# A change to a kernel

A Trainium2 kernel in raw Bass. Each change is traced through the code before it is run; then its result is given, and at the end why.

## The inputs

From the reference program:

~~~python
D_MODEL = 2048
BATCH = 1
SEQ = 256
DEPTH = 1
D_MIX = D_MODEL
D_POOL = D_MIX // 4
D_HYENA = 3 * D_MIX // 8
D_GMLP = D_MIX - D_POOL - D_HYENA
POOL_WINDOWS = (2, 4, 8, 16)
N_POOL_GROUPS = len(POOL_WINDOWS)
POOL_GROUP_DIM = D_POOL // N_POOL_GROUPS
HYENA_GROUP_DIM = 128
N_HYENA_GROUPS = D_HYENA // HYENA_GROUP_DIM
FILTER_BANDS = 16
FILTER_EMB = 1 + 2 * FILTER_BANDS
FILTER_HIDDEN = 64
DECAY_TARGET = 1e-2
FAST_DECAY_PCT = 0.3
SLOW_DECAY_PCT = 1.5
CHUNK = 128
GMLP_HEAD_DIM = 128
N_GMLP_HEADS = D_GMLP // GMLP_HEAD_DIM
D_IN_PROJ = D_POOL + 3 * D_HYENA + 2 * D_GMLP
D_FF = 5632
CONV_WIDTH = 3
RMS_EPS = 1e-6
LN_EPS = 1e-5
CHUNK_2 = 64
N_MEM = 256
NORM_EPS = 1e-6
NEG_INF = -1e30
A_HEADS = 8
A_HEAD_DIM = 128
A_WIDTH = A_HEADS * A_HEAD_DIM
A_LEFT_CHUNKS = 8
A_BAND = (A_LEFT_CHUNKS + 1) * CHUNK_2
REL_CLIP = 128
B_HEADS = 16
B_HEAD_DIM = 64
B_WIDTH = B_HEADS * B_HEAD_DIM
DECAY_LORA = 64
ICLR_LORA = 64
GN_EPS = 64e-5
C_HEADS = 4
C_HEAD_DIM = 256
def setup_inputs(seed=0):
    out = dict(first_inputs(seed))
    for name, value in second_inputs(seed + 1).items():
        if name != "x":
            out[name + "_2"] = value
    return out
def setup_inputs(seed=0):
    import zlib
    import numpy as np
    out = dict(_drawn_inputs(seed))
    spreads = {}
    factors = {'pool_b': 5.084,
     'hy_short_b': 6.621,
     'hy_filt_freq1': 8.0,
     'hy_filt_freq2': 8.0,
     'gm_ln_g': 2.891,
     'gm_ln_b': 7.042,
     'ffn_conv_b': 4.235,
     'a_q_g_2': 8.0,
     'a_k_g_2': 8.0,
     'b_mu_w_2': 64.0,
     'b_k_k_2': 64.0,
     'b_k_a_2': 12.271,
     'b_ln_b_2': 22.113,
     'mem_norm_g_2': 8.0,
     'c_q_g_2': 8.0,
     'c_k_g_2': 8.0,
     'a_rel_bias_2': 8.0,
     'b_w2_2': 5.691,
     'b_ln_w_2': 4.678}
    for name, (base, spread) in spreads.items():
        noise = np.random.default_rng([zlib.crc32(name.encode()), seed]).standard_normal(out[name].shape)
        drawn = base * np.exp(spread * noise) if base else spread * noise
        out[name] = jnp.asarray(drawn.astype(out[name].dtype))
    for name, factor in factors.items():
        out[name] = (out[name] * factor).astype(out[name].dtype)
    return out
~~~

## The kernel

This version passes the check below. Parts that the changes do not touch are left out, as marked.

~~~python
from contextlib import ExitStack, contextmanager
from itertools import count
import numpy as np
import concourse.bass as bass
from concourse import mybir
ALU = mybir.AluOpType
ACT = mybir.ActivationFunctionType
F32 = mybir.dt.float32
F32R = mybir.dt.float32r
AX_X = mybir.AxisListType.X
P = 128
T = 256
D = 2048
KT = D // P
HY = 6
D_HY = HY * P
FF_TILES = 5632 // P
FF_HALF = FF_TILES // 2
CHUNK = 64
NCH = T // CHUNK
# ... lines 21 to 29 left out
RING = 4
UK = 4
# ... lines 32 to 34 left out
U_UP = FF_HALF * 4
U_DOWN = 4 * 11
# ... lines 37 to 75 left out
def hyena_tables():
# ... lines 77 to 83 left out
    tt = np.linspace(0.0, 1.0, T, dtype=f32)[:, None]
# ... lines 85 to 88 left out
    lo = np.log(1e-2)
    deltas = np.linspace(lo / 1.5, lo / 0.3, D_HY, dtype=f32)
# ... lines 91 to 93 left out
    for g, win in enumerate((2, 4, 8, 16)):
# ... lines 95 to 99 left out
MEM_SPLIT = ((), (), (0, 1), (2, 3))
class Counts:
    def __init__(self, eng):
        self.eng = eng
        self.base = {}
        self.extra = {}
    def next(self, key, by=1):
        self.extra[key] = self.extra.get(key, 0) + by
        return self.now(key)
    def now(self, key):
        return self.base.get(key, 0) + self.extra.get(key, 0)
    @contextmanager
    def loop(self, n, per):
        base, extra = self.base, self.extra
        keys = set(base) | set(extra) | set(per)
        before = {k: base.get(k, 0) + extra.get(k, 0) for k in keys}
        self.base, self.extra = {}, {}
        with self.eng.Fori(0, n) as i:
            for k in keys:
                self.base[k] = before[k] + i * per[k] if k in per else before[k]
            yield i
            moved = {k: v for k, v in self.extra.items() if v}
            assert moved == per, f"one iteration moves {moved}"
        self.base = base
        self.extra = {k: extra.get(k, 0) + n * per.get(k, 0) for k in keys}
def build(nc, a):
    out_ap = a["out"]
    with ExitStack() as ctx:
        def sb(name, shape, dt=F32):
# ... lines 129 to 141 stand in the diff
        arena_at = (arena_at + 31) // 32 * 32
        usable = nc.sbuf_usable_end - arena_at
        placed = {}
        def place(name, shape, at, dt=F32):
            size = 4 * int(np.prod(shape[1:]))
            assert at + size <= usable, (name, at + size, usable)
            placed[name] = at + size
# ... lines 149 to 156 stand in the diff
        x0 = place("x0", [P, HY, T], 32 * K)
        z1 = place("z1", [P, HY, T], 38 * K)
        zv = place("zv", [P, HY, T], 44 * K)
# ... lines 160 to 182 left out
        pool_x = place("pool_x", [P, 4, PW], 50 * K)
        pool_a = place("pool_a", [P, 4, PW], 50 * K + 4352)
        pool_b = place("pool_b", [P, 4, PW], 50 * K + 2 * 4352)
# ... lines 186 to 193 stand in the diff
        root2 = place("root2", [P, T], 70 * K)
        root3 = place("root3", [P, T], 71 * K)
        sq2 = place("sq2", [P, 2, T], 96 * K)
        acc_x = place("acc_x", [P, 2, T], 98 * K)
        acc_g = place("acc_g", [P, 2, T], 100 * K)
        gains = place("gains", [P, 2, KT], 102 * K)
# ... lines 200 to 211 left out
        for n, w in (("pr", 257), ("pk", 257), ("pv", 257), ("t0", 256), ("r", 256), ("k0", 256), ("v", 256),
                     ("k2", 256), ("kk", 256), ("sq", 256), ("rk", 256), ("bz", 256), ("ep", 260), ("en", 256),
# ... lines 214 to 222 left out
        S = place("S", [P, 2, P], at)
# ... lines 224 to 238 left out
        memx = place("memx", [P, KT, T], 40 * K)
        mh_hi = place("mh_hi", [P, KT, T], 56 * K, F32R)
        mh_lo = place("mh_lo", [P, KT, T], 72 * K, F32R)
        scratch3 = place("scratch3", [P, KT, T], 88 * K)
# ... lines 243 to 248 left out
        cpair = place("cpair", [P, 2, T], 88 * K)
        cp = place("cp", [P, 2, T], 90 * K)
        msq = place("msq", [P, 2, T], 92 * K)
# ... lines 252 to 265 stand in the diff
        unit_used = sem("unit_used")
        bank_read = [sem(f"bank_read{i}") for i in range(4)]
        psum_for_dve = sem("psum_for_dve")
        psum_for_act = sem("psum_for_act")
        dve_for_pe = sem("dve_for_pe")
# ... lines 271 to 293 left out
        hidden_ready = sem("hidden_ready")
        head_written = sem("head_written")
# ... lines 296 to 301 stand in the diff
            return par[:, bass.ds(COL[name] + i, 1)]
        def con_(name):
            s, n = CC[name]
            return con[:, s:s + n]
        def b4(bank):
            return banks[bank][:, :].rearrange("p (c t) -> p c t", c=4)
# ... lines 308 to 310 left out
        block = ctx.enter_context(nc.Block())
        @block.gpsimd
        def _(pool):
            for dst, src in ((feat[:, :], "feat"), (fw1[:, :], "fw1"), (fw2[:, :], "fw2")):
                pool.dma_start(dst, a[src]).then_inc(filt_in, 16)
            pool.wait_ge(landed[1], 16)
            for dst, src in ((fw3[:, :], "fw3"), (decay[:, :, :], "decay"), (dft[:, :, :, :], "dft")):
                pool.dma_start(dst, a[src]).then_inc(tables_in, 16)
            pool.wait_ge(free_early, 1)
            for dst, src in ((ws[:, :, :], "ws"), (pw[:, :, :], "pw"), (bs[:, :], "bs")):
                pool.dma_start(dst, a[src]).then_inc(mixer_in, 16)
# ... lines 322 to 333 left out
        def _(pe):
            n = Counts(pe)
            slots = count()
            def mm(out, lhsT, rhs, start=True, stop=True):
                return pe.matmul(out, lhsT, rhs, start=start, stop=stop, skip_group_check=True)
            def unit(bank, k0, hi, lo, first, last, tiles=2, fresh=True):
                slot = next(slots) % RING
                pe.wait_ge(split_done, n.next("split"))
                o = p2(bank)
                for kk in range(UK):
                    for t in range(tiles):
                        wh = w_hi[slot][:, kk, t * P:(t + 1) * P]
                        wl = w_lo[slot][:, kk, t * P:(t + 1) * P]
                        rh, rl = hi[:, k0 + kk, :], lo[:, k0 + kk, :]
                        mm(o[:, t, :], wh, rh, first and kk == 0 and t == 0, False)
# ... lines 349 to 354 stand in the diff
                n.next(("fill", bank))
                for u in range(units):
                    if arriving:
                        from_dve()
                    if ready:
                        pe.wait_ge(ready[0], ready[1][u])
                    unit(bank, k0 + UK * u, hi, lo, u == 0, u == units - 1, tiles)
            def from_dve(k=1):
                pe.wait_ge(dve_for_pe, n.next("dve", k))
            def from_act(k=1):
                pe.wait_ge(act_for_pe, n.next("act", k))
            def norm_sums(*accs, k=2):
                from_dve()
                for i, src in enumerate(accs):
# ... lines 369 to 373 left out
            group(0, h_hi, h_lo, filled=False, arriving=True)
            pe.wait_ge(filt_in, 3 * 16)
            mm(banks[3][0:64, 0:T], fw1[:, :], feat[:, :]).then_inc(psum_for_dve, 1)
            group(1, h_hi, h_lo, filled=False)
            from_act()
            mm(banks[3][0:64, 0:T], fw2[:, :], fh[3][:, :]).then_inc(psum_for_dve, 1)
            group(0, h_hi, h_lo)
# ... lines 381 to 388 left out
            group(1, h_hi, h_lo)
            from_dve(4)
            from_dve()
            for q, (tab, src) in enumerate(((0, f_sum), (1, f_bwd))):
# ... lines 393 to 402 left out
            for p in range(4, 9):
                group(p % 2, h_hi, h_lo)
            group(1, h_hi, h_lo)
# ... lines 406 to 413 left out
            group(0, h_hi, h_lo)
            group(1, h_hi, h_lo)
            from_act(4)
            for i, (f, c) in enumerate(((0, 0), (0, 1), (1, 0), (1, 1))):
# ... lines 418 to 425 left out
            group(0, h_hi, h_lo)
            from_dve(3)
            for j in range(HY):
                o = banks[3 + j // 2][:, (j % 2) * T:(j % 2 + 1) * T]
                for i, (src, tab, k) in enumerate(((k_re, 2, 0), (k_re, 2, 1), (k_im, 3, 0), (k_im, 3, 1))):
# ... lines 431 to 437 left out
            group(1, h_hi, h_lo)
# ... lines 439 to 442 left out
            group(0, h_hi, h_lo)
# ... lines 444 to 451 left out
            group(1, h_hi, h_lo)
# ... lines 453 to 462 left out
            for g in range(4):
                m = mm(banks[6 + g // 2][:, (g % 2) * T:(g % 2 + 1) * T], pw[:, g, :], pool_d[:, g, :])
# ... lines 465 to 473 stand in the diff
            n.next(("fill", 3))
            with n.loop(2, {("fill", 0): 13, ("fill", 1): 13, ("fill", 2): 2, ("fill", 3): 2,
                            "split": U_UP + U_DOWN, "hidden": FF_HALF}):
                with n.loop(FF_HALF // 2, {("fill", 0): 1, ("fill", 1): 1, "split": 8}):
                    for b in (1, 0):
                        group(b, h_hi, h_lo, ready=(dve_for_pe, quarters) if b else None)
                for q in range(4):
                    pair = (1, 0) if q % 2 else (2, 3)
                    for b in pair:
                        pe.wait_ge(bank_read[b], n.now(("fill", b)))
                        n.next(("fill", b))
                    for u in range(11):
                        slot = next(slots) % RING
                        if q == 0:
                            pe.wait_ge(hidden_ready, n.next("hidden", 2))
                        pe.wait_ge(split_done, n.next("split"))
                        wh4 = w_hi[slot][:, :, :].rearrange("p k n -> p (k n)").rearrange("p (k n) -> p k n", k=2)
# ... lines 491 to 502 stand in the diff
            ident = con_("ident")
            def per_chunk(bank, lhs, rhs):
                o = b4(bank)
# ... lines 506 to 508 left out
            def turned(bank, src):
                o = b4(bank)
# ... lines 511 to 514 left out
            def part(k, half=None, hi=h_hi, lo=h_lo, banks_of=(0, 1, 0, 1)):
                bank = banks_of[k // 4]
                if half != 1:
                    if k % 4 == 0:
                        pe.wait_ge(bank_read[bank], n.now(("fill", bank)))
                        n.next(("fill", bank))
                    pe.wait_ge(split_done, n.next("split"))
                    part_slot.append(next(slots) % RING)
                slot = part_slot[-1]
                o = p2(bank)
                for kk in {None: range(4), 0: range(2), 1: range(2, 4)}[half]:
                    for t in range(2):
                        wh = w_hi[slot][:, kk, t * P:(t + 1) * P]
                        wl = w_lo[slot][:, kk, t * P:(t + 1) * P]
                        rh, rl = hi[:, (k % 4) * UK + kk, :], lo[:, (k % 4) * UK + kk, :]
                        mm(o[:, t, :], wh, rh, k % 4 == 0 and kk == 0 and t == 0, False)
                        mm(o[:, t, :], wh, rl, False, False)
                        m = mm(o[:, t, :], wl, rh, False, k % 4 == 3 and kk == 3 and t == 1)
                if half != 0:
                    m.then_inc(unit_used, 1)
# ... lines 535 to 544 left out
            def late(units):
# ... lines 546 to 548 left out
                both = small["a_rt"][:, :].rearrange("p (c t) -> p c t", c=NCH)
                per_chunk(3, b_, both).then_inc(psum_for_dve, 1)
                per_chunk(4, a_, b_).then_inc(psum_for_dve, 1)
                per_chunk(5, k_, both).then_inc(psum_for_dve, 1)
# ... lines 553 to 698 left out
            for j in range(4):
# ... lines 700 to 705 left out
                else:
                    pe.wait_ge(bank_read[(j - 1) % 2], n.now(("fill", (j - 1) % 2)))
# ... lines 708 to 731 left out
            pe.wait_ge(bank_read[1], n.now(("fill", 1)))
# ... lines 733 to 746 left out
            with n.loop(4, {("fill", 0): 6, ("fill", 1): 6, "split": 36}):
                for j in range(2):
                    for m3 in range(3):
                        group(0, h_hi, h_lo)
# ... lines 751 to 759 stand in the diff
                cs = slice(4 * c, 4 * c + 4)
                sp.dma_start(x[:, cs, :], a["xT"][:, cs, :]).then_inc(x_in[c], 16)
            sp.dma_start(par[:, :], a["par"]).then_inc(tab_in, 16)
            sp.dma_start(con[:, :], a["con"]).then_inc(tab_in, 16)
            for s in range(RING):
                sp.dma_start(raw[s][:, :, :], a["units"][s].rearrange("p (k n) -> p k n", k=UK))\
                    .then_inc(landed[s], 16)
            with sp.Fori(1, UNITS // RING) as i:
                for s in range(RING):
                    sp.wait_ge(split_done, i * RING + (s - RING + 1))
                    sp.dma_start(raw[s][:, :, :], a["units"][i * RING + s].rearrange("p (k n) -> p k n", k=UK))\
                        .then_inc(landed[s], 16)
            for j in range(8):
                sp.wait_ge(bank_read[j % 2], final_fill[j % 2] + j // 2 + 1)
                sp.dma_start(out_ap[:, 2 * j:2 * j + 2, :], obuf[:, 2 * j:2 * j + 2, :]).then_inc(stored, 16)
            sp.wait_ge(stored, 16 * 8)
        @block.scalar
        def _(act):
            n = Counts(act)
            slots = count()
# ... lines 780 to 783 left out
            def split():
                slot = next(slots) % RING
                u = n.next("unit")
                act.wait_ge(landed[slot], n.next(("landed", slot), 16))
                if not isinstance(u, int) or u > RING:
                    act.wait_ge(unit_used, u - RING)
                copy(w_hi[slot][:, :, :], raw[slot][:, :, :]).then_inc(hi_done, 1)
            def split4(k=4):
                for _ in range(k):
                    split()
            def group_done():
                act.wait_ge(unit_used, n.now("unit") - RING)
# ... lines 796 to 808 left out
            def root_of_mean(dst, src):
                psum()
                to_dve(act.activation(dst, src, ACT.Sqrt, bias=con_("eps6"), scale=1.0 / D))
            def high_halves(f, hi, with_units=False, quarters=range(4)):
                for c in quarters:
                    if with_units:
                        split()
                    cs = slice(4 * c, 4 * c + 4)
                    from_dve()
                    to_dve(copy(hi[:, cs, :], f[:, cs, :]))
# ... lines 819 to 823 left out
            def hyena(p):
                dst = (x0, z1, zv)[p // 3]
# ... lines 826 to 854 left out
            def gelu(p):
                dst = gv if p < 12 else gu
# ... lines 857 to 859 left out
                act.activation(dst[:, j:j + 2, :], p2(p % 2), ACT.Gelu_apprx_tanh).then_inc(bank_read[p % 2], 1)
# ... lines 861 to 874 left out
            act.activation(gv[:, 4:6, :], p2(1), ACT.Gelu_apprx_tanh).then_inc(bank_read[1], 1)
            split4()
            gelu(12)
            act.wait_ge(bank_read[0], n.now(("fill", 0)))
# ... lines 879 to 883 left out
            def pool_in(p, b):
                group_done()
                n.next(("fill", b))
                copy(pool_x[:, 2 * (p - 13):2 * (p - 13) + 2, 8:8 + T], p2(b)).then_inc(bank_read[b], 1)
# ... lines 888 to 905 left out
            with n.loop(4, {("landed", s): 32 for s in range(RING)} | {"unit": 8}):
                split4(8)
            for b in (0, 1):
                n.next(("fill", b), 4)
                act.wait_ge(bank_read[b], n.now(("fill", b)))
            act.activation(spare[:, 0:1], con_("eps6"), ACT.Sqrt)
            root_of_mean(root2[:, :], banks[2][:, 0:T])
            high_halves(scratch2, h_hi)
            def land(k):
                return {("landed", s): 16 * k // RING for s in range(RING)}
            with n.loop(2, land(U_UP + U_DOWN) | {"unit": U_UP + U_DOWN, "dve": 2 * FF_HALF,
                                                  ("fill", 0): 13, ("fill", 1): 13}) as half:
                with n.loop(FF_HALF // 2, land(8) | {"unit": 8, "dve": 4, ("fill", 0): 1, ("fill", 1): 1}) as j:
                    for q, b in enumerate((1, 0)):
                        base = half * (8 * FF_HALF) + j * 16 + 8 * q
                        o = conv_o[:, q, :, :]
                        split4()
                        group_done()
                        n.next(("fill", b))
                        for s in range(2):
                            m = act.activation(o[:, s, :], p2(b)[:, s, :], ACT.Identity,
                                               bias=col("ffn", base + (4 * s + 3)),
                                               scale=col("ffn", base + (4 * s + 1)))
                        to_dve(m)
                        from_dve()
                        to_dve(act.activation(o[:, 0, :], o[:, 0, :], ACT.Silu))
                        from_dve()
                        to_dve(copy(m_hi[:, j * 2 + q, :], conv_m[:, q, :]))
# ... lines 934 to 942 left out
            high_halves(scratch2, h_hi)
# ... lines 944 to 946 left out
            copy(lx[:, 1:257], p2(1)[:, 0, :]).then_inc(bank_read[1], 1)
# ... lines 948 to 951 left out
            def keep(name, bank):
                psum()
                to_pe(copy(flat(bd[name]), banks[bank][:, :]))
            ep4 = small["ep"][:, :].rearrange("p (c t) -> p c t", c=NCH)
            def heads(k, g):
                split()
# ... lines 958 to 960 left out
                if k == 3:
                    copy(small["pr"][:, 1:257], p2(0)[:, 0, :])
                    copy(small["pk"][:, 1:257], p2(0)[:, 1, :]).then_inc(bank_read[0], 1)
                if k == 7:
                    act.wait_ge(keys_ready, n.next("keys"))
                    copy(small["pv"][:, 1:257], p2(1)[:, 0, :])
                    to_dve(act.activation(small["k0"][:, :], p2(1)[:, 1, :], ACT.Tanh, scale=0.5))
# ... lines 968 to 970 left out
                if k == 11:
                    act.activation(qr[:, :, :], p2(0), ACT.Square).then_inc(qk_squared, 1)
                    copy(qk[:, :, :], p2(0)).then_inc(bank_read[0], 1)
# ... lines 974 to 985 left out
                if k == 15:
                    to_pe(copy(avf[:, :], p2(1)[:, 0, :]))
                    to_dve(act.activation(az[:, :], p2(1)[:, 1, :], ACT.Tanh, scale=0.5))
            def queries(k):
                split()
                if k % 4 == 3:
# ... lines 992 to 994 left out
                    copy(cqs[:, 2 * h:2 * h + 2, :], p2(b)).then_inc(bank_read[b], 1)
# ... lines 996 to 1057 left out
            def query_squares(h):
                act.wait_ge(bank_read[h % 2], n.now(("fill", h % 2)))
                to_pe(act.activation(csq[:, :, :], cqs[:, 2 * h:2 * h + 2, :], ACT.Square))
            query_squares(0)
            for h in range(HEADS_C):
# ... lines 1063 to 1080 left out
                act.activation(czs[:, 2 * h:2 * h + 2, :], p2(h % 2), ACT.Silu).then_inc(bank_read[h % 2], 1)
# ... lines 1082 to 1085 left out
            for j in range(4):
# ... lines 1087 to 1094 left out
                copy(cpair[:, :, :], p2(j % 2)).then_inc(bank_read[j % 2], 1)
            for j in range(4):
# ... lines 1097 to 1113 left out
                copy(cpair[:, :, :], p2(j % 2)).then_inc(bank_read[j % 2], 1)
# ... lines 1115 to 1121 left out
            with n.loop(4, land(36) | {"unit": 36, "dve": 2, ("fill", 0): 6, ("fill", 1): 6}) as i:
                for j in range(2):
                    for m3 in range(3):
                        split4()
                        group_done()
                        act.wait_ge(bank_read[1], n.now(("fill", 1)))
                        n.next(("fill", 0))
                        act.activation(gate[:, :, :], p2(0), ACT.Tanh, scale=0.5).then_inc(bank_read[0], 1)
# ... lines 1130 to 1136 left out
        def _(dve):
            n = Counts(dve)
            slots = count()
            def split():
                slot = next(slots) % RING
                dve.wait_ge(hi_done, n.next("unit"))
                dve.tensor_tensor(w_lo[slot][:, :, :], raw[slot][:, :, :], w_hi[slot][:, :, :].bitcast(F32),
                                  ALU.subtract).then_inc(split_done, 1)
# ... lines 1145 to 1147 left out
            def group_done():
                dve.wait_ge(unit_used, n.now("unit") - RING)
# ... lines 1150 to 1153 left out
            def step(ins):
                ins.then_inc(dve_step, 1)
                n.next("step")
            def settle():
                dve.wait_ge(dve_step, n.now("step"))
            def to_pe(ins):
                ins.then_inc(dve_for_pe, 1)
                n.next("to_pe")
            def settle_pe():
                dve.wait_ge(dve_for_pe, n.now("to_pe"))
            def to_act(ins):
                ins.then_inc(dve_for_act, 1)
                n.next("to_act")
            def settle_act():
                dve.wait_ge(dve_for_act, n.now("to_act"))
            def read(ins, b):
                ins.then_inc(bank_read[b], 1)
            def own_bank(b):
                dve.wait_ge(bank_read[b], n.now(("fill", b)))
            def tt(out, x_, y_, op):
                return dve.tensor_tensor(out, x_, y_, op)
# ... lines 1175 to 1179 left out
            def low(lo, f, hi):
                return tt(lo, f, hi.bitcast(F32), ALU.subtract)
            def sum_quarter(c, sq, dst):
                from_act()
                if c == 1:
                    step(tt(dst[:, :, :], sq[:, 0:4, :], sq[:, 4:8, :], ALU.add))
                elif c:
                    step(tt(dst[:, :, :], dst[:, :, :], sq[:, 4 * c:4 * c + 4, :], ALU.add))
                settle()
                if c == 3:
                    to_pe(tt(dst[:, 0:2, :], dst[:, 0:2, :], dst[:, 2:4, :], ALU.add))
            def normalised(src, gain, f, hi, lo, rt, with_units=False, quarters=range(4)):
                def scaled(c):
                    for t in range(4 * c, 4 * c + 4):
                        m = stt(f[:, t, :], src[:, t, :], gain(t), rt[:, :], ALU.mult, ALU.mult)
                    to_act(m)
                scaled(quarters[0])
                for c in quarters:
                    if c < quarters[-1]:
                        scaled(c + 1)
                    if with_units:
                        split()
                    cs = slice(4 * c, 4 * c + 4)
                    from_act()
                    to_pe(low(lo[:, cs, :], f[:, cs, :], hi[:, cs, :]))
# ... lines 1205 to 1208 left out
            def running(tile, first, last=False, gained=False):
                xs = x[:, bass.ds(tile, 2), :]
                dst = acc_x if first else sq2
                step(tt(dst[:, :, :], xs, xs, ALU.mult))
                settle()
                if not first:
                    (to_pe if last and not gained else step)(tt(acc_x[:, :, :], acc_x[:, :, :], sq2[:, :, :], ALU.add))
                if gained:
                    for s in range(2):
                        g2 = gains[:, 0, bass.ds(tile + s, 1)]
                        if first:
# ... lines 1220 to 1223 left out
                settle()
            for c in range(4):
                sum_quarter(c, scratch, acc)
            dve.wait_ge(tab_in, 32)
            inverted(root)
            normalised(x, lambda t: col("norm_mix", t), scratch, h_hi, h_lo, root, with_units=True)
            def taps(dst, b, w0, w2):
                o = p2(b)
                for s in range(2):
                    step(stt(dst[s][:, 1:T], o[:, s, 0:T - 1], w0[s], dst[s][:, 1:T], ALU.mult, ALU.add))
                settle()
                return [lambda s=s: stt(dst[s][:, 0:T - 1], o[:, s, 1:T], w2[s], dst[s][:, 0:T - 1], ALU.mult,
                                        ALU.add) for s in range(2)]
            def hyena(p):
                dst = (x0, z1, zv)[p // 3]
                j = 2 * (p % 3)
                b = p % 2
                from_act()
                n.next(("fill", b))
                last = taps([dst[:, j + s, :] for s in range(2)], b, [col("hy_w", 2 * p + s) for s in range(2)],
                            [col("hy_w", 36 + 2 * p + s) for s in range(2)])
                step(last[0]())
                read(last[1](), b)
            def sine(b_, fr):
                u, k, r = fh[0][:, :], fh[1][:, :], fh[2][:, :]
                psum()
                step(ts(u, banks[3][0:64, 0:T], col(b_)[0:64, :], col(fr)[0:64, :], ALU.add, ALU.mult))
# ... lines 1251 to 1259 left out
                to_act(ts(r, r, PI_CUT, -PI_CUT, ALU.min, ALU.max))
# ... lines 1261 to 1269 left out
            for c in range(2):
                for q in range(4):
                    psum()
                    dst = f_fwd if q < 2 else f_bwd
                    qs = slice((q % 2) * 384, (q % 2 + 1) * 384)
                    to_pe(tt(dst[:, c, qs], banks[3 + q][:, 0:384], decay[:, c, qs], ALU.mult))
# ... lines 1276 to 1291 left out
            for i, (f, c) in enumerate(((0, 0), (0, 1), (1, 0), (1, 1))):
# ... lines 1293 to 1333 left out
            to_act(m)
# ... lines 1335 to 1342 left out
            for j in range(HY):
                m = ts(gv[:, j, :], gv[:, j, :], col("gm_g", j), col("gm_b", j), ALU.mult, ALU.add)
# ... lines 1345 to 1366 left out
            def gated(k, last=None):
                s = 2 * (k % 2)
                to_act(tt(y_part[:, s:s + 2, :], gu[:, 2 * k:2 * k + 2, :],
                          banks[3 + k][:, :].rearrange("p (s t) -> p s t", s=2), ALU.mult))
                settle_act()
                y_low(10 + 2 * k, 2, s, last)
# ... lines 1373 to 1379 left out
            for g in range(4):
                m = ts(y_part[:, g, :], banks[6 + g // 2][:, (g % 2) * T:(g % 2 + 1) * T], col("pool_b", g),
                       col("pool_scale", g), ALU.add, ALU.mult)
            to_act(m)
            settle_act()
            y_low(0, 4, 0, last=True)
# ... lines 1386 to 1389 left out
            gated(2, last=True)
            def residual(tile, b, out=None):
                group_done()
# ... lines 1393 to 1405 stand in the diff
                    own_bank(b)
                    running(i * 4 + 2 * q, False)
            to_pe(dve.memset(lx[:, 0:1], 0.0))
            inverted(root2)
            normalised(x, lambda t: col("norm_ffn", t), scratch2, h_hi, h_lo, root2)
            for b in (2, 3):
# ... lines 1412 to 1418 stand in the diff
                    for q, b in enumerate((1, 0)):
                        base = half * (8 * FF_HALF) + j * 16 + 8 * q
                        o = conv_o[:, q, :, :]
                        split4()
                        from_act()
                        n.next(("fill", b))
                        last = taps([o[:, s, :] for s in range(2)], b, [col("ffn", base + 4 * s) for s in range(2)],
                                    [col("ffn", base + (4 * s + 2)) for s in range(2)])
                        to_act(last[0]())
                        read(last[1](), b)
                        from_act()
                        own_bank(b)
                        to_act(tt(conv_m[:, q, :], o[:, 0, :], o[:, 1, :], ALU.mult))
                        settle_act()
                        from_act()
                        low(m_lo[:, j * 2 + q, :], conv_m[:, q, :], m_hi[:, j * 2 + q, :])\
                            .then_inc(hidden_ready, 1)
                for q in range(4):
# ... lines 1437 to 1445 stand in the diff
            to_pe(dve.memset(lx[:, 0:1], 0.0))
            dve.memset(stat[:, 0:1], 0.0).then_inc(free_lora, 1)
# ... lines 1448 to 1450 left out
            to_act(tt(root3[:, :], root3[:, :], banks[2][:, T:2 * T], ALU.add))
            settle_act()
            inverted(root3)
            normalised(x, lambda t: gains[:, 1, t:t + 1], scratch2, h_hi, h_lo, root3)
# ... lines 1455 to 1460 left out
            to_act(stt(lt[:, :], lt[:, :], col("mu_wa"), lx[:, 1:T + 1], ALU.mult, ALU.add))
# ... lines 1462 to 1467 left out
            def residual_normed(ts_):
                for t in ts_:
                    step(stt(x[:, t, :], x[:, t, :], col("norm_final", t), root2[:, :], ALU.mult, ALU.mult))
            a4, b4_ = (t[:, :, :].rearrange("p g (c t) -> p (g c) t", t=CHUNK) for t in (cum, ping))
            def prefix(k):
                src, dst = ((a4, b4_), (b4_, a4))[k % 2]
                s = 1 << k
                step(tt(dst[:, :, s:CHUNK], src[:, :, s:CHUNK], src[:, :, 0:CHUNK - s], ALU.add))
                step(dve.tensor_copy(dst[:, :, 0:s], src[:, :, 0:s]))
# ... lines 1477 to 1484 left out
            def heads(k, g):
                rw = lambda c: col("rwkv", g * RW_COLS + c)
                icl_g = icl[:, bass.ds(g, 1), :].rearrange("p o t -> p (o t)")
                split()
                if k % 4 == 3:
                    n.next(("fill", (k // 4) % 2))
                if k == 6:
                    own_bank(0)
                    prev, now = shift("pr")
                    step(tt(sm["t0"][:, :], prev, now, ALU.subtract))
# ... lines 1495 to 1497 left out
                    step(stt(sm["r"][:, :], sm["t0"][:, :], rw(MU_R), now, ALU.mult, ALU.add))
                    step(stt(sm["k0"][:, :], sm["k2"][:, :], rw(MU_K), nowk, ALU.mult, ALU.add))
                    settle()
                    step(ts(sm["kk"][:, :], sm["k0"][:, :], rw(K_K)))
                    step(ts(sm["t0"][:, :], icl_g, 1.0, rw(K_A), ALU.subtract, ALU.mult))
                    settle()
                    step(tt(sm["sq"][:, :], sm["kk"][:, :], sm["kk"][:, :], ALU.mult))
# ... lines 1505 to 1509 left out
                if k == 8:
                    from_act()
                    prev, now = shift("pv")
# ... lines 1513 to 1528 left out
                if k == 13:
                    dve.wait_ge(sums_read, n.now("sums"))
# ... lines 1531 to 1550 left out
            def late(units, g):
# ... lines 1552 to 1583 left out
                dve.wait_ge(bias_used, n.now("bias") + 1)
# ... lines 1585 to 1629 left out
                dve.wait_ge(bank_read[1], n.now(("fill", 1)))
# ... lines 1631 to 1675 left out
            for h in range(HEADS_C):
# ... lines 1677 to 1691 left out
                if h >= 2:
                    normalised(memx, lambda t: col("mem_g", t), scratch3, mh_hi, mh_lo, memroot,
                               quarters=MEM_SPLIT[h])
                n.next(("fill", h % 2))
            def keys(j):
# ... lines 1697 to 1699 left out
                for s in range(2):
                    m = stt(mk[:, 2 * j + s, :], cpair[:, s, :], col("ck_g", s), mroot[:, :], ALU.mult, ALU.mult)
                    (step, to_act)[s](m)
            for j in range(4):
                split()
# ... lines 1705 to 1709 left out
            for j in range(4):
                split()
# ... lines 1712 to 1715 left out
                split()
# ... lines 1717 to 1720 left out
                to_act(ts(cstat[:, 2:4], cstat[:, 0:2], -1.0 / 16))
# ... lines 1722 to 1735 left out
            for c in range(6):
                from_act()
                cs = slice(4 * c, 4 * c + 4)
                m = low(ya_lo[:, cs, :], yall[:, cs, :], ya_hi[:, cs, :])
            to_pe(m)
            settle_pe()
            with n.loop(4, {"unit": 36, "act": 2, "to_act": 2, "step": 2, ("fill", 0): 6, ("fill", 1): 6,
                            "merged": 2}) as i:
                for j in range(2):
                    for m3 in range(3):
# ... lines 1746 to 1751 left out
                        dst = mtmp if m3 else macc
                        read(stt(dst[:, :, :], gate[:, :, :], 1.0, p2(1), ALU.add, ALU.mult), 1)
                        own_bank(1)
                        if m3:
                            (to_act if m3 == 2 else step)(tt(macc[:, :, :], macc[:, :, :], mtmp[:, :, :], ALU.add))
                            settle()
                    settle_act()
                    from_act()
                    hi = mg_hi[:, bass.ds(i * 4 + 2 * j, 2), :].bitcast(F32)
# ... lines 1761 to 1774 stand in the diff
          "inv": (P, 4, T), "lora": (P, 1024), "bias": (HEADS_A, P, 384)}
def lay_out(v):
    def tiles(vec):
        return np.ascontiguousarray(vec.reshape(-1, P).T)
    def units(w, cols):
        w = w[:, cols].reshape(-1, UK, P, len(cols) // UN, UN)
        return w.transpose(3, 0, 2, 1, 4).reshape(-1, P, UK * UN)
    def cols_of(tile_list):
        return np.concatenate([np.arange(t * P, (t + 1) * P) for t in tile_list])
    def down(w, half):
        w = w[half * FF_HALF * P:(half + 1) * FF_HALF * P].reshape(11, 2, P, 4, 512)
        return w.transpose(3, 0, 2, 1, 4).reshape(-1, P, UK * UN)
# ... lines 1787 to 1790 left out
    for half in range(2):
        ts_ = [t for j in range(half * FF_HALF, (half + 1) * FF_HALF) for t in (j, FF_TILES + j)]
        parts += [units(up, cols_of(ts_)), down(v["ffn_w_down"][0], half)]
    w2 = v["w_in_2"][0]
    AQ, AK, AV, AZ, BR, BK_, BV, BZ = (8 * i for i in range(8))
    lora = np.zeros((D, UN), np.float32)
    lora[:, 0:P] = w2[:, 64 * P:65 * P]
    parts.append(units(lora, np.arange(UN)))
    loop = [t for g in range(8) for t in (BR + g, BK_ + g, BV + g, BZ + g, AQ + g, AK + g, AV + g, AZ + g)]
    parts.append(units(w2, cols_of(loop)))
    CQ, GA = 65, 81
    parts.append(units(w2, cols_of(range(CQ, CQ + 16))))
    parts.append(units(v["w_mem_kv_2"][0], np.arange(D)))
    ups = [v[n][0] for n in ("w_up_a_2", "w_up_b_2", "w_up_c_2")]
    for j in range(8):
        for m in range(3):
            t = GA + 16 * m + 2 * j
            parts.append(units(w2, cols_of([t, t + 1])))
# ... lines 1809 to 1814 left out
    put("norm_mix", tiles(v["norm_mix"][0]))
    put("pool_b", tiles(v["pool_b"][0]))
    put("pool_scale", tiles(v["pool_scale"][0]))
    for k in range(3):
        put("hy_w", tiles(v["hy_short_w"][0][k]), 18 * k)
    put("hy_b", tiles(v["hy_short_b"][0]))
    put("hy_skip", tiles(v["hy_skip"][0]))
    put("gm_g", tiles(v["gm_ln_g"][0]))
    put("gm_b", tiles(v["gm_ln_b"][0]))
    put("norm_ffn", tiles(v["norm_ffn"][0]))
    ffn = np.stack([tiles(t) for t in (*v["ffn_conv_w"][0], v["ffn_conv_b"][0])], axis=-1)
    ffn = ffn.reshape(P, 2, FF_TILES, 4).transpose(0, 2, 1, 3).reshape(P, -1)
    put("ffn", ffn)
    put("norm_final", tiles(v["norm_final"]))
    put("norm_g", tiles(v["norm_g_2"][0]))
    put("mem_g", tiles(v["mem_norm_g_2"][0]))
# ... lines 1831 to 1836 left out
    put("w0", tiles(v["b_w0_2"][0]))
# ... lines 1838 to 1873 left out
~~~

## The check

Each version is built for the chip and then run in the instruction-level simulator with its race detector on. The run must end, and the outputs must be finite and agree with the reference within bounds. A version can fail by a data race, a semaphore race, a deadlock, NaN or inf, wrong values, a read of memory that it has not written, or a refusal by the build. The simulator fills memory that was never written with NaN and refuses most reads of bytes that still belong to an earlier tile.

## Change 1, to the kernel above

~~~diff
--- before.py
+++ after.py
@@ -129,13 +129,14 @@
             return ctx.enter_context(nc.sbuf_tensor(name, shape, dt))
         def sem(name):
             return ctx.enter_context(nc.semaphore(name))
-        banks = [ctx.enter_context(nc.psum_tensor(f"bank{i}", [P, 512], F32)) for i in range(8)]
+        wide = [ctx.enter_context(nc.psum_tensor(f"wide{i}", [P, 2, 2 * T], F32)) for i in range(4)]
+        banks = [wide[i // 2][:, i % 2, :] for i in range(8)]
         raw = [sb(f"raw{i}", [P, UK, UN]) for i in range(RING)]
         w_hi = [sb(f"w_hi{i}", [P, UK, UN], F32R) for i in range(RING)]
         w_lo = [sb(f"w_lo{i}", [P, UK, UN], F32R) for i in range(RING)]
         x = sb("x", [P, KT, T])
-        h_hi = sb("h_hi", [P, KT, T], F32R)
-        h_lo = sb("h_lo", [P, KT, T], F32R)
+        h_both = sb("h_both", [P, 2, KT, T], F32R)
+        h_hi, h_lo = h_both[:, 0], h_both[:, 1]
         par = sb("par", [P, NPAR])
         con = sb("con", [P, NCONST])
         arena_at = nc.sbuf_base
@@ -149,8 +150,8 @@
             return nc.alloc_sbuf_tensor_at(name, shape, dt, offset=arena_at + at)
         K = 1024
         spare = place("spare", [P, 8], 105 * K)
-        y_hi = place("y_hi", [P, KT, T], 0, F32R)
-        y_lo = place("y_lo", [P, KT, T], 16 * K, F32R)
+        y_both = place("y_both", [P, 2, KT, T], 0, F32R)
+        y_hi, y_lo = y_both[:, 0], y_both[:, 1]
         scratch = place("scratch", [P, KT, T], 0)
         root = place("root", [P, T], 103 * K)
         acc = place("acc", [P, 4, T], 99 * K)
@@ -186,8 +187,8 @@
         inv = place("inv", [P, 4, T], 64 * K)
         pool_d = place("pool_d", [P, 4, T], 32 * K)
         y_part = place("y_part", [P, 4, T], 88 * K)
-        m_hi = place("m_hi", [P, FF_HALF, T], 0, F32R)
-        m_lo = place("m_lo", [P, FF_HALF, T], 22 * K, F32R)
+        m_both = place("m_both", [P, 2, FF_HALF, T], 0, F32R)
+        m_hi, m_lo = m_both[:, 0], m_both[:, 1]
         scratch2 = place("scratch2", [P, KT, T], 46 * K)
         conv_o = place("conv_o", [P, 2, 2, T], 62 * K)
         conv_m = place("conv_m", [P, 2, T], 66 * K)
@@ -252,14 +253,14 @@
         mroot = place("mroot", [P, T], 94 * K)
         cstat = place("cstat", [P, 16], 95 * K)
         cpt = [place(f"cpt{h}", [P, 2, T], (96 + 2 * h) * K) for h in range(HEADS_C)]
-        ya_hi = place("ya_hi", [P, 24, T], 24 * K, F32R)
-        ya_lo = place("ya_lo", [P, 24, T], 48 * K, F32R)
-        gate = place("gate", [P, 2, T], 72 * K)
-        macc = place("macc", [P, 2, T], 74 * K)
-        mtmp = place("mtmp", [P, 2, T], 76 * K)
-        mg_hi = place("mg_hi", [P, KT, T], 78 * K, F32R)
-        mg_lo = place("mg_lo", [P, KT, T], 0, F32R)
-        obuf = place("obuf", [P, KT, T], 24 * K)
+        ya_hi = place("ya_hi", [P, 24, T], 32 * K, F32R)
+        ya_lo = place("ya_lo", [P, 24, T], 56 * K, F32R)
+        gate = place("gate", [P, 2, T], 80 * K)
+        macc = place("macc", [P, 2, T], 82 * K)
+        mtmp = place("mtmp", [P, 2, T], 84 * K)
+        mg_both = place("mg_both", [P, 2, KT, T], 0, F32R)
+        mg_hi, mg_lo = mg_both[:, 0], mg_both[:, 1]
+        obuf = place("obuf", [P, KT, T], 32 * K)
         landed = [sem(f"unit_landed{i}") for i in range(RING)]
         hi_done = sem("hi_done")
         split_done = sem("split_done")
@@ -296,6 +297,9 @@
         merged_ready = sem("merged_ready")
         stored = sem("stored")
         PROJ = [banks[0], banks[1], banks[3], banks[4]]
+        WIDE = [wide[0], wide[1], wide[2], wide[3]]
+        def part_of(b, s):
+            return WIDE[b][:, :, s * T:(s + 1) * T]
         def p2(b):
             return PROJ[b][:, :].rearrange("p (s t) -> p s t", s=2)
         def col(name, i=0):
@@ -349,6 +353,23 @@
                         mm(o[:, t, :], wh, rl, False, False)
                         m = mm(o[:, t, :], wl, rh, False, last and kk == UK - 1 and t == tiles - 1)
                 m.then_inc(unit_used, 1)
+            def wide_unit(bank, k0, both, first, last):
+                slot = next(slots) % RING
+                pe.wait_ge(split_done, n.next("split"))
+                for kk in range(UK):
+                    for t in range(2):
+                        o = WIDE[bank][:, t, :]
+                        mm(o, w_hi[slot][:, kk, t * P:(t + 1) * P], both[:, :, k0 + kk, :], first and kk == 0, False)
+                        m = mm(o[:, 0:T], w_lo[slot][:, kk, t * P:(t + 1) * P], both[:, 0, k0 + kk, :], False,
+                               last and kk == UK - 1)
+                m.then_inc(unit_used, 1)
+            def wide_group(bank, both, units=4, ready=None):
+                pe.wait_ge(bank_read[bank], n.now(("fill", bank)))
+                n.next(("fill", bank))
+                for u in range(units):
+                    if ready:
+                        pe.wait_ge(ready[0], ready[1][u])
+                    wide_unit(bank, UK * u, both, u == 0, u == units - 1)
             def group(bank, hi, lo, k0=0, units=4, tiles=2, filled=True, arriving=False, ready=None):
                 if filled:
                     pe.wait_ge(bank_read[bank], n.now(("fill", bank)))
@@ -465,9 +486,11 @@
             m.then_inc(psum_for_dve, 1)
             group(0, h_hi, h_lo)
             most, rest = n.next("dve"), n.next("dve")
+            for b in (0, 1):
+                pe.wait_ge(bank_read[b], n.now(("fill", b)))
             with n.loop(4, {("fill", 0): 1, ("fill", 1): 1, "split": 8}):
-                group(1, y_hi, y_lo, ready=(dve_for_pe, (most, most, most, rest)))
-                group(0, y_hi, y_lo)
+                wide_group(1, y_both, ready=(dve_for_pe, (most, most, most, rest)))
+                wide_group(0, y_both)
             norm_sums(acc_x)
             quarters = [n.next("dve") for _ in range(4)]
             n.next(("fill", 2))
@@ -491,12 +514,10 @@
                         wl4 = w_lo[slot][:, :, :].rearrange("p k n -> p (k n)").rearrange("p (k n) -> p k n", k=2)
                         for kk in range(2):
                             for t in range(4):
-                                o = p2(pair[t // 2])[:, t % 2, :]
+                                o = WIDE[pair[t // 2]][:, t % 2, :]
                                 wh, wl = wh4[:, kk, t * P:(t + 1) * P], wl4[:, kk, t * P:(t + 1) * P]
-                                rh, rl = m_hi[:, 2 * u + kk, :], m_lo[:, 2 * u + kk, :]
-                                mm(o, wh, rh, u == 0 and kk == 0 and t % 2 == 0, False)
-                                mm(o, wh, rl, False, False)
-                                m = mm(o, wl, rh, False, u == 10 and kk == 1 and t % 2 == 1)
+                                mm(o, wh, m_both[:, :, 2 * u + kk, :], u == 0 and kk == 0, False)
+                                m = mm(o[:, 0:T], wl, m_both[:, 0, 2 * u + kk, :], False, u == 10 and kk == 1)
                         m.then_inc(unit_used, 1)
             norm_sums(acc_x, acc_g)
             group(1, h_hi, h_lo, tiles=1, arriving=True)
@@ -751,9 +772,11 @@
                         group(1, ya_hi, ya_lo, k0=8 * m3, units=2,
                               ready=None if j or m3 else (dve_for_pe, (y_split, y_split)))
             final_fill.update({b: n.now(("fill", b)) for b in (0, 1)})
+            for b in (0, 1):
+                pe.wait_ge(bank_read[b], n.now(("fill", b)))
             with n.loop(4, {("fill", 0): 1, ("fill", 1): 1, "split": 8}):
-                group(0, mg_hi, mg_lo, ready=(merged_ready, (6, 6, 6, 8)))
-                group(1, mg_hi, mg_lo)
+                wide_group(0, mg_both, ready=(merged_ready, (6, 6, 6, 8)))
+                wide_group(1, mg_both)
         @block.sync
         def _(sp):
             for c in range(4):
@@ -1393,13 +1416,15 @@
                 n.next(("fill", b))
                 t = x[:, bass.ds(tile, 2), :]
                 dst = t if out is None else out[:, bass.ds(tile, 2), :]
-                read(tt(dst, t, p2(b), ALU.add), b)
+                step(tt(dst, t, part_of(b, 0), ALU.add))
+                settle()
+                read(tt(dst, dst, part_of(b, 1), ALU.add), b)
             step(dve.memset(acc_x[:, :, :], 0.0))
             step(tt(gains[:, 0, :], par[:, COL["norm_final"]:COL["norm_final"] + KT],
                     par[:, COL["norm_final"]:COL["norm_final"] + KT], ALU.mult))
             step(tt(gains[:, 1, :], par[:, COL["norm_final"]:COL["norm_final"] + KT],
                     par[:, COL["norm_g"]:COL["norm_g"] + KT], ALU.mult))
-            with n.loop(4, {"unit": 8, ("fill", 0): 1, ("fill", 1): 1, "step": 4}) as i:
+            with n.loop(4, {"unit": 8, ("fill", 0): 1, ("fill", 1): 1, "step": 6}) as i:
                 for q, b in enumerate((1, 0)):
                     split4()
                     residual(i * 4 + 2 * q, b)
@@ -1412,7 +1437,7 @@
                 n.next(("fill", b))
                 dve.memset(conv_m[:, 0, 0:1], 0.0).then_inc(bank_read[b], 1)
                 own_bank(b)
-            with n.loop(2, {"unit": U_UP + U_DOWN, "act": 3 * FF_HALF, "to_act": 2 * FF_HALF, "step": 2 * FF_HALF + 31,
+            with n.loop(2, {"unit": U_UP + U_DOWN, "act": 3 * FF_HALF, "to_act": 2 * FF_HALF, "step": 2 * FF_HALF + 39,
                             ("fill", 0): 13, ("fill", 1): 13, ("fill", 2): 2, ("fill", 3): 2}) as half:
                 with n.loop(FF_HALF // 2, {"unit": 8, "act": 6, "to_act": 4, "step": 4, ("fill", 0): 1,
                                            ("fill", 1): 1}) as j:
@@ -1437,9 +1462,13 @@
                     split4(11)
                     group_done()
                     for s, b in enumerate((1, 0) if q % 2 else (2, 3)):
+                        t = x[:, 4 * q + 2 * s:4 * q + 2 * s + 2, :]
+                        step(tt(t, t, part_of(b, 0), ALU.add))
+                    settle()
+                    for s, b in enumerate((1, 0) if q % 2 else (2, 3)):
                         n.next(("fill", b))
                         t = x[:, 4 * q + 2 * s:4 * q + 2 * s + 2, :]
-                        read(tt(t, t, p2(b), ALU.add), b)
+                        read(tt(t, t, part_of(b, 1), ALU.add), b)
                     for s, b in enumerate((1, 0) if q % 2 else (2, 3)):
                         own_bank(b)
                         running(4 * q + 2 * s, q == 0 and s == 0, gained=True)
@@ -1761,14 +1790,16 @@
                     stt(mg_lo[:, bass.ds(i * 4 + 2 * j, 2), :], macc[:, :, :], 0.5, hi, ALU.mult, ALU.subtract)\
                         .then_inc(merged_ready, 1)
                     dve.wait_ge(merged_ready, n.next("merged"))
-            with n.loop(3, {"unit": 8, ("fill", 0): 1, ("fill", 1): 1}) as i:
+            with n.loop(3, {"unit": 8, ("fill", 0): 1, ("fill", 1): 1, "step": 2}) as i:
                 for b in (0, 1):
                     split4()
                     residual(i * 4 + 2 * b, b, obuf)
             split4()
             residual(12, 0, obuf)
             dve.wait_ge(unit_used, UNITS)
-            read(tt(obuf[:, 14:16, :], x[:, 14:16, :], p2(1), ALU.add), 1)
+            step(tt(obuf[:, 14:16, :], x[:, 14:16, :], part_of(1, 0), ALU.add))
+            settle()
+            read(tt(obuf[:, 14:16, :], obuf[:, 14:16, :], part_of(1, 1), ALU.add), 1)
 SHAPES = {"units": (UNITS, P, UK * UN), "xT": (P, KT, T), "memT": (P, KT, T), "par": (P, NPAR),
           "con": (P, NCONST), "feat": (33, T), "fw1": (33, 64), "fw2": (64, 64), "fw3": (64, 2 * D_HY),
           "dft": (P, 4, 2, T), "decay": (P, 2, D_HY), "ws": (P, HY, P), "pw": (P, 4, P), "bs": (1, HY * P),
~~~

### Trace

1. The diff by hunk.
   - PSUM becomes four tensors `wide[0..3]` of [128,2,512] F32; `banks[i]` is now a view of them. `h_hi`/`h_lo` become halves of `h_both`.
   - `y_both` and `m_both` replace two tensors each.
   - `ya_*`, `gate`, `macc`, `mtmp` and `obuf` move up 8 KiB; `mg_both` goes to offset 0.
   - `WIDE` and `part_of` are new.
   - `wide_unit` and `wide_group` are new on PE.
   - The mixer output loop uses them, with two added `bank_read` waits.
   - The FFN down projection writes `WIDE[pair]`.
   - The final loop does likewise, with two added waits.
   - DVE `residual`, the FFN residual and the last tile add in two halves; step counts become 6, 39 and 2.

2. Bank numbers. `WIDE[0]` is banks 0,1; `WIDE[1]` is 2,3; `WIDE[2]` is 4,5; `WIDE[3]` is 6,7. `PROJ` stays banks 0,1,3,4. So semaphore `bank_read[1]` guards bank 1 for `group(1)` but banks 2,3 for `wide_group(1)`, while bank 1 in wide use is guarded by `bank_read[0]`. Each change of use needs both counts, or some other order.

3. Arithmetic of `wide_unit`. The moving operand `both[:, :, k0 + kk, :]` is 2×256 = 512 columns and the output `WIDE[bank][:, t, :]` is one 2 KiB bank, the limit the Trainium skill's PSUM page gives. `first and kk == 0` starts each t's own bank, so each is cleared once. Columns 0:T collect wh·rh + wl·rh and T:2T collect wh·rl. Their sum equals the old three products. The DVE adds take one PSUM input each, and legal ones.

4. DVE chains. `step(tt(dst, t, part_of(b, 0)))`, `settle()`, then `read(tt(dst, dst, part_of(b, 1)))`: the wait closes the read of `dst`. Counts: two residuals per mixer trip add 2 to 4, giving 6; four quarters with two steps each add 8 to 31, giving 39; the final loop has two residuals, giving 2. The loop assertions hold.

5. SBUF. `y_both` covers 0–32 KiB and `m_both` 0–44 KiB, exactly the old pairs. `mg_both` is 0–32, `ya_hi` 32–56, `ya_lo` 56–80, `gate`, `macc` and `mtmp` 80–86, `obuf` 32–48; live together, these do not overlap apart from `obuf` over `ya_hi`. `obuf` is first written after `group_done` of the first wide group, by which time PE has finished reading `ya_hi`. The place of `yall` and the attention operands is in left-out lines, so nothing further is claimed about the shift.

6. Mixer loop, entry. Before it PE waits for `bank_read` 0 and 1 at the current fills. Can that hang? The reader of a group splits four units ahead and then waits `unit_used` for the group just finished, so it needs nothing of the next group. Bank 3, newly written by `wide_group(1)`, was read by `gated(0)`, whose `settle_act()` precedes the `y_low` that produces tiles 10 and 11; `most` guards units covering them. No hang and no overlap seen.

7. Mixer loop, trips and exit. Trip 0: PE fills 2,3, then 0,1. DVE reads 2,3 under `bank_read[1]` and 0,1 under `bank_read[0]`. Trips 1 to 3 repeat this with each set guarded by its own count. On leaving, `norm_sums(acc_x)` starts with `from_dve()`, and DVE's `to_pe` comes after `own_bank` of both. The first FFN `group(1)` on bank 1 also waits for `quarters`, produced later still. Closed.

8. FFN, q changes within a half. q=0 writes banks 4–7. q=1 waits `bank_read[1]` and `bank_read[0]` for both members of `pair` before any matmul, so the reads of banks 0 and 1 by the conv groups are over. q=2 waits for 2 and 3, q=3 again for 1 and 0. DVE reads 4–7 while PE writes 0–3 and the reverse; no common bank.

9. FFN, from half 0 q=3 to half 1. q=3 leaves results in `WIDE[1]` (2,3) and `WIDE[0]` (0,1). DVE does both `part_of(b, 0)` adds, `settle()`, then in order b=1, b=0:
   `read(tt(t, t, part_of(b, 1), ALU.add), b)`.
   The b=1 add reads banks 2,3 and raises `bank_read[1]`. The b=0 add then reads `WIDE[0][:, :, T:2T]`, the upper halves of banks 0 **and** 1, and raises `bank_read[0]`.
   PE meanwhile starts half 1 with `for b in (1, 0): group(b, ...)`, so `group(1)` first. It writes `p2(1)`, bank 1. Its waits are `bank_read[1]` at the fill count, `ready` and `split_done`.

10. Does `bank_read[1]` cover bank 1? With 13 fills per half, PE needs `bank_read[1]` raised 13 times in half 0, and the thirteenth is raised by the b=1 add over banks 2,3. It says nothing of the b=0 add, which comes after it on DVE. `ready` compares `dve_for_pe` with the fixed `quarters`, long since reached.

11. Does `split_done` cover it? The suspicion would close if the first unit of half 1 were split only after `own_bank(0)`. DVE's `group_done` waits `unit_used >= n.now("unit") - RING`, and for that to mean "this group finished" DVE must run four units ahead. The mixer trip shows it: `split4()`, then `residual` with `group_done()`. Therefore `split4(11)` of q=3 ends four units into half 1, before the residual. With u the last unit of half 0, units u+1..u+4 have been split before q=3 is read; group(1)'s four units need only those. So `split_done` does not order PE behind the b=0 add.

12. Other waits. `group` has none on `bank_read[0]` until `group(0)`, which follows `group(1)`. PE therefore begins on bank 1 as soon as the b=1 add completes, just when DVE issues or runs the b=0 add on that same bank, all partitions. The first matmul has start set and overwrites columns 0:T; the t=1 product then goes to columns T:2T, the very ones being read. The PSUM page of the Trainium skill states that a TensorE write and a VectorE read in one bank and quadrant collide without arbitration, even at different columns.

13. Remaining transitions. After half 1, `norm_sums(acc_x, acc_g)` has `from_dve()` behind both `own_bank` calls, so `group(1, ..., tiles=1)` is ordered. At the final loop the added waits cover banks 0 and 1, and `merged_ready` stands behind the DVE work. `sp` still waits on counts raised by the last add.

14. Weighing. The arithmetic, step counts and printed placements hold. The half 0 to half 1 change of use leaves DVE's read of bank 1 through `WIDE[0]` unordered with PE's write through `PROJ[1]`, on every schedule. No deadlock or refusal was found ahead of it. The forecast is a reported race on PSUM bank 1, ahead of any wrong value.

Verdict before the run: it fails with a data race (chance of passing: 6 in 100).

### Result

The version failed with a data race.

~~~text
PsumBankConflict: PSUM bank conflict (core 0): PE WRITE(wide0) and the earlier DVE READ(wide0) both use PSUM bank 1, partitions 0-31, and nothing orders them: the earlier instruction is DVE instruction #623 and engine PE is only synchronized with DVE instructions through #622.
Prior Instruction I-10633 : DVE TensorTensor out=[dt.float32@x_set+3584:[[4096, 128], [1, 512]]] in=[dt.float32@x_set+3584:[[4096, 128], [1, 512]], dt.float32@wide0_set+256:[[1024, 128], [512, 2], [1, 256]]] op=AluOpType.add  update:S[bank_read0]++1
Current Instruction I-2312 :  PE Matmult wait:S[split_done]>=R[PE_tmp_2309] out=[dt.float32@wide0_set+512:[[1024, 128], [1, 256]]] in=[dt.float32r@h_both_set:[[8192, 128], [1, 256]], dt.float32r@w_hi0_set:[[1024, 128], [1, 128]]] start_tensor_calc=True stop_tensor_calc=False tile_size=(128, 128) tile_position=(0, 0) 
~~~

## Trying a fix

Steps 9 to 12 hold. DVE #623 reads `wide0_set+256` with step 512, `part_of(0, 1)`, into `x_set+3584`, tile 14 of q=3. PE, synchronized through #622, starts half 1 at `wide0_set+512`, bank 1. Its `group(1, ...)` must also await `bank_read[0]`; other printed changes of use are ordered.

~~~diff
--- before.py
+++ after.py
@@ -498,4 +498,6 @@
             with n.loop(2, {("fill", 0): 13, ("fill", 1): 13, ("fill", 2): 2, ("fill", 3): 2,
                             "split": U_UP + U_DOWN, "hidden": FF_HALF}):
+                for b in (0, 1):
+                    pe.wait_ge(bank_read[b], n.now(("fill", b)))
                 with n.loop(FF_HALF // 2, {("fill", 0): 1, ("fill", 1): 1, "split": 8}):
                     for b in (1, 0):
~~~

At each half PE now waits for every earlier fill of both semaphores, so the b=0 add ends before `group(1)` writes bank 1. That add needs only used units and units already split, so the wait should not deadlock; `n.now` moves no count. Half 0 finds both counts reached. The main remaining risk is the 8 KiB shift of the tiles around `ya_hi`, whose neighbours are partly in left-out lines and which the first run never reached. Chance of passing: 84 in 100.

The patched version passed the check.

The pass confirms that the added waits order the b=0 add before `group(1)`, and that the moved tiles pass; the patched version was not run on a chip. It cures the fault and gives up the overlap of that add with `group(1)`. In half 0 both waits repeat earlier order. "must also await `bank_read[0]`" is too strong: raising `bank_read[1]` after both adds would do too. No other printed place needs mending.

## Why change 1 failed

The rule comes from the code: `bank_read[1]` guards bank 1 in `PROJ` but banks 2 and 3 in `WIDE`, so here its count, raised by the b=1 add, does not cover the b=0 add that reads bank 1 through `WIDE[0]` and comes after it on DVE. Before the change both FFN uses went through `p2(1)`, bank 1, and one semaphore covered them.

By the Trainium skill's PSUM page such a write and read in one bank and quadrant raise an error and can corrupt the read, so a chip is exposed too (not run).

The trace in hindsight. The forecast was right, and by the real cause. Steps 9 to 12 decided it, and they hold. The recount agrees: 11 + 2 = 13 fills per half, and four units of lead are just the four that the next group needs. The result settles step 11's doubt that `split_done` could order PE. Step 6's claim that `most` covers tiles 10 and 11 rests on left-out lines, as does the placement that step 5 leaves open; the patched version passed with both as they are. The trace named no second fault, and the run of the patched version showed none.

To carry over. When PSUM banks are regrouped so that one semaphore index guards different banks in two phases, check at each change of phase, loop wrap included, that each write is ordered after every earlier reader of the bank it writes, whichever index that reader raises. Banks that the write does not touch need no such order.
